# A change to a kernel

A Trainium2 kernel in raw Bass. Each change is traced through the code before it is run; then its result is given, and at the end why.

## The inputs

From the reference program:

~~~python
D_MODEL = 1024
BATCH = 1
SEQ = 256
DEPTH = 1
HEAD_DIM = 64
BLK = 128
NEG_INF = -1e30
SWA_WINDOW = 128
A_Q_HEADS = 4
A_KV_HEADS = 2
A_GROUP = A_Q_HEADS // A_KV_HEADS
A_COLS = (A_Q_HEADS + 2 * A_KV_HEADS) * HEAD_DIM
DILATED_PAIRS = ((128, 1), (512, 4), (2048, 16))
B_N_GROUPS = len(DILATED_PAIRS)
B_HEADS_PER_GROUP = 4
B_HEADS = B_N_GROUPS * B_HEADS_PER_GROUP
B_COLS = 3 * B_HEADS * HEAD_DIM
SEQ_ALIGN = BLK * max(d for _, d in DILATED_PAIRS)
C_HEADS = 8
C_NOPE = 64
C_ROPE = 32
C_V = 64
Q_LORA = 256
KV_LORA = 128
ROPE_THETA = 10000.0
C_COLS = Q_LORA + KV_LORA + C_ROPE
N_IN = A_COLS + B_COLS + C_COLS
D_MIX = A_Q_HEADS * HEAD_DIM + B_HEADS_PER_GROUP * HEAD_DIM + C_HEADS * C_V
N_BUCKETS = 32
MAX_DISTANCE = 2048
N_BIAS_HEADS = A_Q_HEADS + B_HEADS
N_GROUPS = 4
EXPERTS_PER_GROUP = 8
N_EXPERTS = N_GROUPS * EXPERTS_PER_GROUP
TOP_K = 2
D_EXPERT = 256
ROW_BLK = 256
DEEPNORM_ALPHA = (2 * DEPTH) ** 0.25
DEEPNORM_BETA = (8 * DEPTH) ** -0.25
def setup_inputs(seed=0):
    out = dict(first_inputs(seed))
    for name, value in second_inputs(seed + 1).items():
        if name != "x":
            out[name + "_2"] = value
    return out
def setup_inputs(seed=0):
    import zlib
    import numpy as np
    out = dict(_drawn_inputs(seed))
    spreads = {}
    factors = {'sinks': 7.357,
     'rel_bias': 2.99,
     'mla_q_norm': 4.641,
     'b_route_group': 4.45,
     'gqa_q_norm_2': 8.0,
     'gqa_k_norm_2': 8.0,
     'mem_norm_2': 8.0,
     'diff_lambda_2': 2.882,
     'diff_subln_2': 8.0,
     'b_route_expert': 2.982}
    for name, (base, spread) in spreads.items():
        noise = np.random.default_rng([zlib.crc32(name.encode()), seed]).standard_normal(out[name].shape)
        drawn = base * np.exp(spread * noise) if base else spread * noise
        out[name] = __import__('jax').numpy.asarray(drawn.astype(out[name].dtype))
    for name, factor in factors.items():
        out[name] = (out[name] * factor).astype(out[name].dtype)
    return out
~~~

## The kernel

This version passes the check below. Parts that the changes do not touch are left out, as marked.

~~~python
import math
from contextlib import ExitStack
import numpy as np
import concourse.bass as bass
from concourse import mybir
F32 = mybir.dt.float32
BF16 = mybir.dt.bfloat16
F32R = mybir.dt.float32r
I32 = mybir.dt.int32
ALU = mybir.AluOpType
ACT = mybir.ActivationFunctionType
X = mybir.AxisListType.X
P = 128
T = 256
D = 1024
KC = D // P
COLS = 256
# ... lines 18 to 21 left out
HD = 64
# ... lines 23 to 29 left out
BIAS_HEADS = A_HEADS + B_HEADS * B_GROUPS
VALS = 3 * P - 1
GROUPS, PER_GROUP = 4, 8
EXPERTS = GROUPS * PER_GROUP
# ... lines 34 to 37 left out
PLACES = P // AT_ONCE
BUNCHES = EXPERTS // AT_ONCE
ROUNDS = T // PLACES
ABSENT = -1024.0
LAYERS = 2
D_HEADS, G_HEADS, M_HEADS = 6, 6, 4
TILES2 = 24
V_TILES = (6, 7, 8, 16)
GATE_TILES = (9, 10, 11, 17, 18, 19, 22, 23)
LAMBDA_INIT = [0.8 - 0.6 * math.exp(-0.3 * l) for l in range(LAYERS)]
_WIDTHS = [("ident", P), ("swap", P), ("headsum", P), ("before", P), ("cos_lin", T), ("sin_lin", T),
           ("cos_ax", T), ("sin_ax", T), ("causal", P), ("cos_c", 2 * HALF), ("sin_c", 2 * HALF),
           ("places", T), ("first32", EXPERTS), ("round_from", (ROUNDS - 1) * BUNCHES)]
CONST = {}
_at = 0
for _name, _w in _WIDTHS:
# ... lines 54 to 56 left out
def constants():
# ... lines 58 to 62 left out
    c["swap"] = (partner[:, None] == p[None, :]).astype(f)
# ... lines 64 to 67 left out
    own = inv[p % 16][:, None]
    sign = np.where(p % 32 < 16, -1.0, 1.0)[:, None]
    lin = (t[None, :].astype(f) * own).astype(f)
    c["cos_lin"], c["sin_lin"] = np.cos(lin), np.sin(lin) * sign
    place = np.where((p % HD < 32)[:, None], (t // 64)[None, :], (t % 64)[None, :]).astype(f)
    ax = (place * own).astype(f)
    c["cos_ax"], c["sin_ax"] = np.cos(ax), np.sin(ax) * sign
# ... lines 75 to 77 left out
    c["cos_c"], c["sin_c"] = np.cos(ang).reshape(P, -1), np.sin(ang).reshape(P, -1)
    c["places"] = np.broadcast_to(t[None, :], (P, T))
# ... lines 80 to 82 left out
    table = np.concatenate([np.asarray(c[n], f).reshape(P, -1) for n, _ in _WIDTHS], axis=1)
# ... lines 84 to 92 left out
    for g, dil in enumerate(DILATIONS):
# ... lines 94 to 101 left out
ITEMS += [f"bunch{b}_{k}" for b in range(BUNCHES) for k in range(3 * AT_ONCE)]
LOAD_ORDER2 = [0, 1, 2, 3, 4, 7, 8, 6, 9, 10, 5, 11]
for _l in range(LAYERS):
    ITEMS += [f"in{_l}_{n}" for n in LOAD_ORDER2] + [f"out{_l}_{s}" for s in range(4)]
ITEM = {name: n for n, name in enumerate(ITEMS)}
# ... lines 107 to 112 left out
PIECES = {f"bunch{b}_{k}": 2 for b in range(BUNCHES) for k in range(GATE_UP)}
def slot_of(n):
    if n < FIRST_EXPERT:
        return n % MIXERS_RING
    return EXPERT_SLOTS[(n - FIRST_EXPERT) % EXPERT_RING] if n < FIRST2 else (n - FIRST2) % MIXERS_RING
def bunch_item(b, j):
# ... lines 119 to 125 stand in the diff
    jobs = [("xt", k) for k in range(4)] + [("bias",), ("cnat", 0), ("cnat", 1), ("vec",)]
    jobs += [("tile1", n) for n in range(4)]
    jobs += [("ct",), ("tile1", 4), ("ckt",), ("avn",), ("cq", 0, 0), ("cq", 0, 1), ("cq", 1, 0), ("cq", 1, 1)]
    jobs += [("tile1", 5)] + [("ck", k) for k in range(4)] + [("cv", 0), ("cv", 1)]
    jobs += [("tile1", 10)] + [("cqt", k) for k in range(4)] + [("tile1", 11)]
    turns.append((jobs, None))
# ... lines 132 to 136 left out
    for n, s in enumerate(steps):
# ... lines 138 to 143 left out
    jobs = [("y1", s, tt) for s, tt in Y_ORDER]
    jobs += [("mv", 0, 0), ("mv", 0, 1)]
    jobs += [("x1t", k) for k in range(4)] + [("logit",), ("logitT",), ("mv", 1, 0), ("mv", 1, 1), ("rank",)]
    turns.append((jobs, None))
    turns.append(([], "experts"))
    for l in range(LAYERS):
        jobs = [("xt2", l, tt, half) for tt in range(2) for half in range(2)]
        for n in range(6):
            jobs.append(("tile2", l, n))
            if n >= 1:
                jobs.append(("swap", l, n - 1))
        turns.append((jobs, None))
# ... lines 156 to 158 left out
        before, behind = ([[] for _ in range(len(steps) + 2)] for _ in range(2))
        before[0].append(("swap", l, 5))
        for n, own in enumerate(tiles):
            for t in own:
                if 12 <= t <= 15:
                    behind[n + 1].append(("hsq", l, t))
                    before[n + 2].append(("swap", l, t))
                if t in V_TILES:
                    behind[n + 1].append(("vn", l, t))
        for n in range(3):
            behind[6 + 2 * n].append(("hso", l, n))
        for n, s in enumerate(steps):
            turns.append((before[n] + [("tile2", l, t) for t in tiles[n]] + behind[n], s))
        turns += [([], None), ([], None)]
# ... lines 173 to 179 stand in the diff
    return sum(BY_DVE[m] == BY_DVE[n] for m in range(n + 1))
STEPS = [s for _, s in TURNS if isinstance(s, tuple)]
STEP = {s: n for n, s in enumerate(STEPS)}
S_JOBS = {"A": 1, "B": 3, "C": 1, "D": 2, "G": 1, "M": 1}
T_JOBS = {"A": 1, "B": 3, "C": 1, "D": 1, "G": 1, "M": 1}
# ... lines 185 to 190 left out
def outputs_together():
    groups = []
    for n, (kind, l, h) in enumerate(STEPS):
# ... lines 194 to 199 left out
OUT_OF = {n: g for g, steps in enumerate(OUTS) for n in steps}
# ... lines 201 to 204 left out
LONG = ("tile1", "bv", "mk", "tile2")
S_OWNER = [n for n, s in enumerate(STEPS) for _ in range(S_JOBS[s[0]])]
def item_of(job):
    kind = job[0]
# ... lines 209 to 215 left out
    if kind == "y1":
        return [f"w_out{job[1]}"]
    if kind in ("mk", "mv"):
        return [f"mem_{kind[1]}{job[1]}"]
    if kind == "tile2":
        return [f"in{job[1]}_{job[2] // 2}"]
    if kind == "y2":
        return [f"out{job[1]}_{job[2]}"]
    return []
LAST_JOB = {}
for _n, _job in enumerate(JOBS):
# ... lines 227 to 230 left out
OF_TILES, OF_ITEMS = ("tile1", "tile2"), ("bv", "y1", "y2")
SPLITS = []
for _job in JOBS:
# ... lines 234 to 236 left out
SPLIT = {what: n for n, what in enumerate(SPLITS)}
UNIT_OWNER = [n for n, what in enumerate(SPLITS) for _ in range(1 if what[0] in OF_TILES else 2)]
def units_before(split):
    return UNIT_OWNER.index(split)
def users(split):
    what = SPLITS[split]
    return [JOB[what]] if what[0] in OF_TILES else [JOB[what + (tt,)] for tt in range(2)]
def freed_by(split):
    before = [UNIT_OWNER[u - UNITS] for u, owner in enumerate(UNIT_OWNER) if owner == split and u >= UNITS]
# ... lines 246 to 249 left out
OPENING = [SPLIT[("tile1", 0)]] + [SPLIT[("tile2", l, 0)] for l in range(LAYERS)]
# ... lines 251 to 266 left out
X_PARTS = [[(ALL, slice(4 * half, 4 * half + 4), ALL) for half in range(2)]] + [
# ... lines 268 to 270 left out
MIX_PARTS = [[(4, 8), (0, 3), (3, 4)]] + [[(0, 7), (7, 8)]] * LAYERS
# ... lines 272 to 275 left out
def build(nc, ins, out):
    ctx = ExitStack()
    with ctx:
        def sb(name, shape, dt=F32):
            return ctx.enter_context(nc.sbuf_tensor(name, shape, dt))
        def sem(name):
            return ctx.enter_context(nc.semaphore(name))
# ... lines 283 to 299 left out
        bias = sb("bias", [P, BIAS_HEADS * T])
# ... lines 301 to 308 left out
        router_w = sb("router_w", [P, KC * (GROUPS + EXPERTS)])
# ... lines 310 to 314 left out
        def c_(name):
            a, b = CONST[name]
            return const[:, a:b]
        ident, swap, headsum, before = c_("ident"), c_("swap"), c_("headsum"), c_("before")
# ... lines 319 to 339 left out
        tile3 = tiles[:, :].rearrange("p (n t) -> p n t", n=TILES2)
# ... lines 341 to 343 left out
        bias3 = bias[:, :].rearrange("p (h t) -> p h t", h=BIAS_HEADS)
# ... lines 345 to 348 left out
        post_row = bias[:, 0:2048].rearrange("p (n d) -> p n d", n=2)
# ... lines 350 to 355 left out
        w_uq = bias[:, 1024:2560].rearrange("p (k n) -> p k n", k=2)
        w_ukv = bias[:, 2560:3584]
# ... lines 358 to 373 left out
        beyond_ring = {12: bias[:, 2048:4096], 13: probsT[:, :], 14: mixT[:, :], 15: xT[:, :], 16: k_c[:, :]}
# ... lines 375 to 396 left out
        sub_g = col(2)
        stats4 = ln_stats.rearrange("p (t c s) -> p t c s", t=2, c=2)
        mv3 = ln_mv.rearrange("p (t s) -> p t s", t=2)
        bucket_sb, rel_sb = probsT[0:N_BUCKETS, 0:VALS + 1], probsT[0:N_BUCKETS, 384:384 + BIAS_HEADS]
        unseen_sb, bias_sb = probsT[0:BIAS_HEADS, 512:512 + VALS], probsT[0:BIAS_HEADS, 1024:1024 + VALS]
# ... lines 402 to 407 stand in the diff
        def exp_tile(n):
            m = GATE_TILES.index(n)
            return k_c[:, T * m:T * m + T]
        rt = [0]
        def rcol(n):
# ... lines 413 to 421 left out
        chosen, gates, rank = rcol(64), rcol(64), rcol(64)
# ... lines 423 to 425 left out
        rank3 = rank.rearrange("p (t e) -> p t e", t=2)
# ... lines 427 to 431 left out
        loaded = [sem(f"loaded{s}") for s in range(EXPERT_RING)]
        x_in, const_in, vec_in, small_in = sem("x_in"), sem("const_in"), sem("vec_in"), sem("small_in")
        const_rest_in = sem("const_rest_in")
        ln1_in, ln2_in, post_in = sem("ln1_in"), sem("ln2_in"), sem("post_in")
        table_in, bias_out, bias_in, mem_in = sem("table_in"), sem("bias_out"), sem("bias_in"), sem("mem_in")
        bias_b_in = sem("bias_b_in")
        p_ready = sem("p_ready")
        p_act, p_dve = sem("p_act"), sem("p_dve")
        setup = sem("setup")
        c_sums, c_rstd, c_scaled = sem("c_sums"), sem("c_rstd"), sem("c_scaled")
        qc_roped, kc_roped = sem("qc_roped"), sem("kc_roped")
        scores, maxed, exped = sem("scores"), sem("maxed"), sem("exped")
        normed, turned, turned_out = sem("normed"), sem("turned"), sem("turned_out")
        o_ready, o_out = sem("o_ready"), sem("o_out")
        mem_sum, mem_scaled = sem("mem_sum"), sem("mem_scaled")
        ln_var, ln_rstd, ln_done = sem("ln_var"), sem("ln_rstd"), sem("ln_done")
        route_dif, route_exp, route_m, route_x = sem("route_dif"), sem("route_exp"), sem("route_m"), sem("route_x")
        chosen_done, routed = sem("chosen_done"), sem("routed")
        placed, gathered_ready, gathered_out = sem("placed"), sem("gathered_ready"), sem("gathered_out")
        back_ready, back_out = sem("back_ready"), sem("back_out")
        gu_half = sem("gu_half")
        gu_ready, gate_exped, hidden_done = sem("gu_ready"), sem("gate_exped"), sem("hidden_done")
        hT_ready, hT_out = sem("hT_ready"), sem("hT_out")
        y_ready, y0_out, y1_out, summed = sem("y_ready"), sem("y0_out"), sem("y1_out"), sem("summed")
        more_in, more_down_in, more_used = sem("more_in"), sem("more_down_in"), sem("more_used")
        moe_done = sem("moe_done")
        x_scaled = sem("x_scaled")
# ... lines 459 to 464 stand in the diff
        highs, lows = sem("highs"), sem("lows")
        x_highs, x_lows, mix_highs, mix_lows = sem("x_highs"), sem("x_lows"), sem("mix_highs"), sem("mix_lows")
# ... lines 467 to 474 stand in the diff
        def hsq_nth(l, n):
            order = [j[2] for j in JOBS if j[0] == "hsq" and j[1] == l]
            return l * len(order) + order.index(n) + 1
        block = ctx.enter_context(nc.Block())
        @block.sync
        def _(sp):
            def source(name):
# ... lines 482 to 492 left out
                if name[:2] == "b_":
                    at = A_COLS + 768 * "qkv".index(name[2]) + 256 * int(name[3])
# ... lines 495 to 498 left out
                if name[:4] == "mem_":
                    at = 256 * "kv".index(name[4])
# ... lines 501 to 515 left out
            def free_for_experts(n):
# ... lines 517 to 533 left out
                elif k == 15:
                    sp.wait_ge(p_ready, JOB[("logit",)] + 1)
                elif k == 16:
                    sp.wait_ge(p_ready, JOB[("mv", 1, 1)] + 1)
                else:
                    sp.wait_ge(p_ready, JOB[("y1", 3, 1)] + 1)
# ... lines 540 to 544 left out
            def load_expert(n):
# ... lines 546 to 548 left out
                to = expert_slot(n)
                if j < GATE_UP:
                    half = j // AT_ONCE
                    for m, name in enumerate(("w_expert_gate", "w_expert_up")):
# ... lines 553 to 560 left out
            for n in range(FIRST_EXPERT):
# ... lines 562 to 564 left out
                if n == 2:
                    sp.dma_start(const[:, P:N_CONST], ins["const_table"][:, P:N_CONST]).then_inc(const_rest_in, 16)
                    sp.wait_ge(p_dve, taken(JOB[("bias",)]))
# ... lines 568 to 609 left out
        def _(pool):
# ... lines 611 to 633 left out
            pool.wait_ge(p_ready, JOB[("cv", 1)] + 1)
            pool.dma_start(bias3[:, A_HEADS:BIAS_HEADS, :], shifted_rows(A_HEADS, BIAS_HEADS - A_HEADS)
                           ).then_inc(bias_b_in, 16)
            pool.wait_ge(p_ready, JOB[("mt", 3)] + 1)
            for n, name in enumerate(("ln1_g", "ln1_b")):
                pool.dma_start(ln_row[:, n, :], ins[name][0].partition_broadcast(P)).then_inc(ln1_in, 16)
            pool.wait_ge(ln_done, 2)
            for n, name in enumerate(("ln2_g", "ln2_b")):
                pool.dma_start(ln_row[:, n, :], ins[name][0].partition_broadcast(P)).then_inc(ln2_in, 16)
# ... lines 643 to 648 stand in the diff
                pe.wait_ge(loaded[slot_of(ITEM[name])], all_loaded(ITEM[name]))
            def product(dst, left, right, first, last):
                pe.matmul(dst, left[0], right[0], start=first, stop=False)
                pe.matmul(dst, left[0], right[1], start=False, stop=False)
                return pe.matmul(dst, left[1], right[0], start=False, stop=last)
# ... lines 654 to 662 left out
            def natural_product(dst, job, low, order, waits):
                pe.wait_ge(lows, SPLIT[job[:-1]] + 1)
                w = split_of(SPLIT[job[:-1]])
                own = slice(P * job[-1], P * job[-1] + P)
                for k in order:
                    if k in waits:
                        pe.wait_ge(mix_lows, waits[k])
                    mm = product(dst[:, 0:COLS], (a_high3[:, k, own], low[:, k, own]), [a[:, k, :] for a in w],
                                 k == order[0], k == order[-1])
                return mm
            def output_product(dst, job, phase):
                order = [k for a, b in MIX_PARTS[phase] for k in range(a, b)]
                waits = {a: mix_part(phase, n) for n, (a, b) in enumerate(MIX_PARTS[phase])}
                return natural_product(dst, job, mix_low3, order, waits if job[-2:] == (0, 0) else {})
            def from_act(job):
                pe.wait_ge(p_act, taken(JOB[job]))
            def from_dve(job):
                pe.wait_ge(p_dve, taken(JOB[job]))
# ... lines 681 to 691 left out
            def run(job, j):
                kind = job[0]
                dst = bank(6 + j % 2)
                if j >= 2:
                    if BY_DVE[j - 2]:
                        pe.wait_ge(p_dve, taken(j - 2))
                    else:
                        pe.wait_ge(p_act, taken(j - 2))
# ... lines 700 to 710 left out
                elif kind == "bias":
# ... lines 712 to 714 left out
                elif kind == "cnat":
                    from_act(("xt", 3))
# ... lines 717 to 721 left out
                elif kind == "avn":
                    from_act(("tile1", 3))
                    for tt in range(2):
                        mm = pe.transpose(dst[:, P * tt:P * tt + P], tile3[:, 3, P * tt:P * tt + P], ident)
# ... lines 726 to 738 left out
                elif kind == "cq":
                    from_act(("ct",))
# ... lines 741 to 745 left out
                elif kind == "ck":
                    from_act(("ckt",))
# ... lines 748 to 752 left out
                elif kind == "cv":
                    from_act(("ckt",))
# ... lines 755 to 766 left out
                elif kind == "y1":
# ... lines 768 to 771 left out
                elif kind == "mk":
                    l, n = job[1:]
                    from_act(("mt", 3))
# ... lines 775 to 784 left out
                elif kind == "logit":
                    from_act(("x1t", 3))
# ... lines 787 to 790 left out
                elif kind == "logitT":
                    from_dve(("logit",))
# ... lines 793 to 796 left out
                elif kind == "rank":
# ... lines 798 to 804 left out
                elif kind == "xt2":
# ... lines 806 to 809 left out
                                       diagonal[:, P * tt:P * tt + P], start=True, stop=True)
                elif kind == "tile2":
                    mm = turned_product(dst, job, job[1] + 1)
                elif kind == "vn":
                    l, n = job[1:]
# ... lines 815 to 824 stand in the diff
                elif kind == "hso":
                    l, n = job[1:]
                    pe.wait_ge(o_squared, 3 * l + n + 1)
                    mm = pe.matmul(dst[:, 0:T], headsum, sq_tile(n), start=True, stop=True)
                elif kind == "y2":
# ... lines 830 to 839 left out
            def run_scores(step):
                kind, l, h = STEPS[step]
                n = s_first(step)
                if kind == "A":
                    for tile in (h % 2, 2):
                        from_act(("tile1", tile))
                    base = HD * (h // 2)
                    q, k = tile3[base:base + HD, h % 2, :], tile3[base:base + HD, 2, :]
# ... lines 848 to 850 left out
                elif kind == "C":
                    from_act(("cqt", 3))
# ... lines 853 to 860 left out
                elif kind == "B":
                    for g in range(B_GROUPS):
                        from_act(("tile1", 10 + 2 * g + 1))
                    base = HD * (h % 2)
                    def qk(g):
                        return (tile3[base:base + HD, 4 + 2 * g + h // 2, :],
                                tile3[base:base + HD, 10 + 2 * g + h // 2, :])
# ... lines 868 to 880 left out
                elif kind == "D":
                    pe.wait_ge(roped, max(rope_nth(l, h // 2), rope_nth(l, 3 + h // 2)))
                    banks = [s_bank(n), s_bank(n + 1)]
                    for tt in range(2):
                        for m in range(2):
                            base = HD * (h % 2) + 32 * m
                            q, k = tile3[base:base + 32, h // 2, :], tile3[base:base + 32, 3 + h // 2, :]
# ... lines 888 to 891 left out
                elif h % 2 == 0:
                    if kind == "G":
                        pe.wait_ge(k_copied, l + 1)
                    else:
                        from_act(("tile2", l, 20 + h // 2))
                    two = []
                    for m in range(2):
                        rows = slice(HD * m, HD * m + HD)
                        if kind == "G":
                            own = 15 if m == (h + m) // 3 else 16
                            two.append((s_bank(n + m), tile3[rows, 12 + h // 2, :], tile3[rows, own, :]))
# ... lines 903 to 1024 left out
            def more_bunch(n):
# ... lines 1026 to 1029 left out
                for e in range(AT_ONCE):
                    pe.wait_ge(more_in, n * (32 * AT_ONCE) + 32 * (e + 1))
                    for m, w in enumerate((more_g, more_u)):
# ... lines 1033 to 1058 left out
            def experts():
                pe.wait_ge(p_act, taken(JOB[("mv", 1, 1)]))
                pe.wait_ge(p_dve, taken(JOB[("rank",)]))
# ... lines 1062 to 1098 left out
            out_due = None
            for jobs, what in TURNS:
                if what in STEP:
                    step = STEP[what]
                    run_scores(step)
# ... lines 1104 to 1109 stand in the diff
                        run_out(out_due)
                        out_due = None
                if out_due is not None:
                    run_out(out_due)
                    out_due = None
# ... lines 1115 to 1119 left out
                elif jobs == []:
# ... lines 1121 to 1128 left out
        def _(act):
            chain = [0]
            def link(ins_):
                chain[0] += 1
                ins_.then_inc(act_chain, 1)
                act.wait_ge(act_chain, chain[0])
# ... lines 1135 to 1138 left out
            def take(job, j):
# ... lines 1140 to 1144 left out
                elif kind in ("xt", "x1t"):
                    k = job[1]
                    to = xT_1 if kind == "xt" else xT3
                    op = act.activation(to[:, 2 * k:2 * k + 2, :], src.rearrange("p (c t) -> p c t", c=2), ACT.Copy)
                elif kind == "cnat":
                    op = act.activation(c_nat[:, job[1], :], src[:, 0:C_COLS], ACT.Copy)
                elif kind == "tile1":
                    n = job[1]
                    q = n < 2 or 4 <= n < 10
                    op = act.activation(tile3[:, n, :], src[:, 0:T], ACT.Copy, scale=(HD ** -0.5 if q else 1.0))
# ... lines 1155 to 1194 left out
                elif kind == "tile2":
                    l, n = job[1:]
                    if 12 <= n <= 15:
                        act.activation(sq_tile(n), src[:, 0:T], ACT.Square).then_inc(squared, 1)
# ... lines 1199 to 1218 left out
                op.then_inc(p_act, 1)
            def gate_sigmoid(l, n):
                e = exp_tile(n)
                act.wait_ge(p_act, taken(JOB[("tile2", l, n)]))
                link(act.activation(e, e, ACT.Ln, bias=1.0))
                act.activation(e, e, ACT.Exp, scale=-1.0).then_inc(sigmoid, 1)
            def exps(step):
# ... lines 1226 to 1255 left out
                else:
                    s = bank(b0 % 3)
                    for tt in range(2):
                        op = act.activation(pr[:, T * tt:T * tt + T], s[:, T * tt:T * tt + T], ACT.Exp,
                                            bias=n_[:, tt:tt + 1], scale=HD ** -0.5, accum_out=s_[:, tt:tt + 1])
# ... lines 1261 to 1281 left out
            def layer_stats(n, tt):
                act.wait_ge(ln_var, 2 * n + tt + 1)
                inverse_root(ln_rs[:, tt:tt + 1], mv3[:, tt, 1:2], bias=eps5).then_inc(ln_rstd, 1)
# ... lines 1285 to 1299 left out
            def x_high(phase, part):
                if phase == 0:
                    act.wait_ge(p_act, taken(JOB[("xt", 3)]))
                else:
                    act.wait_ge(p_dve, taken(JOB[("xt2", phase - 1, part // 2, part % 2)]))
                own = X_PARTS[phase][part]
                act.activation(a_high3[own], (xT3 if phase else xT_1)[own], ACT.Copy).then_inc(x_highs, 1)
            def mix_high(phase, part):
                if part == 0:
                    act.wait_ge(p_ready, max(users(SPLIT[("y1", 0) if phase == 0 else ("y2", phase - 1, 0)] - 1)) + 1)
# ... lines 1310 to 1312 left out
                own = slice(*MIX_PARTS[phase][part])
                act.activation(a_high3[:, own, :], mix3[:, own, :], ACT.Copy).then_inc(mix_highs, 1)
# ... lines 1315 to 1320 left out
            def gathered_part(i, half, to):
                act.wait_ge(gathered_ready, 2 * i + half + 1)
                act.activation(to[:, 4 * half:4 * half + 4, :], bank(4 + half).rearrange("p (k s) -> p k s", k=4), ACT.Copy
# ... lines 1324 to 1368 left out
            for jobs, what in TURNS:
                if what in STEP:
                    step = STEP[what]
                    exps(step)
                    out_due = due_out(step) if STEPS[step - 2][0] == "D" else None
                    if what == ("C", 0, 0):
                        memory()
                    if what == ("B", 0, 2):
# ... lines 1377 to 1382 stand in the diff
                        for tt in range(2):
                            start_layer(0, tt)
                    if job == ("xt2", 1, 0, 0):
                        start_layer(1, 1)
                    if job[0] == "xt2":
# ... lines 1388 to 1391 left out
                    if not BY_DVE[j]:
# ... lines 1393 to 1402 left out
                        if job == ("tile2", 0, 3):
                            act.wait_ge(lam_sum, 1)
                            act.activation(lam_e, lam_s, ACT.Exp).then_inc(lam_exp, 1)
                    elif job[:2] == ("y1", 3):
                        layer_stats(0, job[2])
                    elif job[0] == "logitT":
# ... lines 1409 to 1412 left out
                    if job[0] == "tile2" and job[2] in GATE_TILES:
# ... lines 1414 to 1423 left out
                elif what is not None:
# ... lines 1425 to 1429 left out
                    if what[0] in "DG" and STEP[what] - STEP[("D", what[1], 0)] in (4, 6, 8):
                        n = (STEP[what] - STEP[("D", what[1], 0)]) // 2 - 2
                        act.wait_ge(o_out, OUT_OF[STEP[("D", what[1], 2 * n)]] + 1)
                        act.activation(sq_tile(n), mix3[:, n, :], ACT.Square).then_inc(o_squared, 1)
                elif jobs == []:
# ... lines 1435 to 1446 left out
        def _(dve):
            chain = [0]
            def link(ins_):
                chain[0] += 1
                ins_.then_inc(dve_chain, 1)
                dve.wait_ge(dve_chain, chain[0])
            def rope4(dst1, dst2, cos, sin, t, last=None):
                t1, t2, t3, t4 = t
                dve.tensor_tensor(t1, dst1, cos, ALU.mult)
                dve.tensor_tensor(t2, dst2, sin, ALU.mult)
                dve.tensor_tensor(t3, dst1, sin, ALU.mult)
                link(dve.tensor_tensor(t4, dst2, cos, ALU.mult))
# ... lines 1459 to 1468 left out
            def rms(dst, src, n, junk, eps):
                link(dve.tensor_tensor_reduce(out=junk, in0=src, in1=src, scale=1.0, scalar=0.0,
                                              op0=ALU.mult, op1=ALU.add, accum_out=dst))
                return dve.tensor_scalar(dst, dst, 1.0 / n, eps, ALU.mult, ALU.add)
            def lambda_sums():
# ... lines 1474 to 1477 left out
                for l in range(LAYERS):
                    op = dve.tensor_reduce(lam_s[:, 2 * l:2 * l + 2], lp[:, l, :, 0, :], X, ALU.add)
                op.then_inc(lam_sum, 1)
            def latent_sums():
                dve.wait_ge(p_act, taken(JOB[("cnat", 1)]))
# ... lines 1483 to 1489 left out
            def latent_norm():
# ... lines 1491 to 1502 left out
                rope4(c_nat[:, :, a:a + HALF], c_nat[:, :, a + HALF:a + 2 * HALF],
                      c_("cos_c").rearrange("p (t n) -> p t n", t=2), c_("sin_c").rearrange("p (t n) -> p t n", t=2),
                      t).then_inc(kc_roped, 1)
            def latent_rope():
                dve.wait_ge(p_act, taken(JOB[("cq", 1, 1)]))
                for tt in range(2):
                    q = qc_nat[:, tt, :].rearrange("p (h n) -> p h n", h=C_HEADS)
                    a, b = (c_(n)[:, HALF * tt:HALF * tt + HALF].unsqueeze(1).to_broadcast([P, C_HEADS, HALF])
# ... lines 1511 to 1516 left out
            def take(job, j):
# ... lines 1518 to 1520 left out
                if kind == "bias":
                    dve.wait_ge(table_in, 48)
                    dve.tensor_tensor(bias_sb, src[0:BIAS_HEADS, 0:VALS], unseen_sb, ALU.add).then_inc(p_dve, 1)
                elif kind == "y1":
                    s, tt = job[1:]
                    xs = x2[:, tt, 256 * s:256 * s + 256]
                    dve.scalar_tensor_tensor(xs, xs, ALPHA, src[:, 0:256], ALU.mult, ALU.add).then_inc(p_dve, 1)
                elif kind == "logit":
                    n = GROUPS + EXPERTS
                    dve.tensor_scalar(logitT_sb[0:n, :], src[0:n, 0:T], route_b[0:n, :], None, ALU.add
                                      ).then_inc(p_dve, 1)
                elif kind == "logitT":
                    dve.tensor_copy(lg, src[:, 0:72].rearrange("p (t n) -> p t n", t=2)).then_inc(p_dve, 1)
                elif kind == "xt2":
                    l, tt, half = job[1:]
                    g = vecs[:, 8 * l + 4 * half:8 * l + 4 * half + 4].unsqueeze(2).to_broadcast([P, 4, P])
                    dve.tensor_tensor(xT3[:, 4 * half:4 * half + 4, P * tt:P * tt + P],
                                      src.rearrange("p (c t) -> p c t", c=4), g, ALU.mult).then_inc(p_dve, 1)
                elif kind == "rank":
                    e = EXPERTS
                    link(dve.tensor_tensor(rank, src[:, 0:2 * e], chosen, ALU.mult))
                    link(dve.tensor_scalar(e_sc, chosen, -ABSENT, ABSENT, ALU.mult, ALU.add))
# ... lines 1543 to 1567 stand in the diff
                link(dve.tensor_copy(tile3[0:HD, 16, :], tile3[HD:P, 15, :]))
                dve.tensor_copy(tile3[HD:P, 16, :], tile3[0:HD, 15, :]).then_inc(k_copied, 1)
            def maxes(step):
                kind, l, h = STEPS[step]
                par = step % 2
# ... lines 1573 to 1577 left out
                def biased(dst, s, b, m):
                    return dve.tensor_tensor_reduce(out=dst, in0=s, in1=b, scale=1.0, scalar=LOW, op0=ALU.add,
# ... lines 1580 to 1619 left out
            def norms(step):
# ... lines 1621 to 1626 left out
                if kind == "A":
                    link(dve.tensor_tensor(s_[:, 0:2], s_[:, 0:2], sink_e[:, 2 * par:2 * par + 2], ALU.add))
                link(dve.reciprocal(s_[:, 0:w], s_[:, 0:w]))
                if kind == "D":
# ... lines 1631 to 1635 left out
                    for tt in range(2):
                        op = dve.scalar_tensor_tensor(pr[:, T * tt:T * tt + T], pr[:, 512 + T * tt:512 + T * tt + T],
                                                      s_[:, 2 + tt:3 + tt], pr[:, T * tt:T * tt + T],
                                                      ALU.mult, ALU.add)
# ... lines 1640 to 1644 left out
            def outs(group):
# ... lines 1646 to 1650 left out
                if kind in "GM":
# ... lines 1652 to 1655 left out
                    dve.tensor_tensor(mix3[rows, chunk, :], src, tile3[rows, n, :], ALU.mult).then_inc(o_out, 1)
# ... lines 1657 to 1675 left out
            def first_of(one, score, best, values3, n):
                def wide(a):
                    return a.unsqueeze(2).to_broadcast([P, 2, n])
                order = c_("first32")[:, EXPERTS - n:EXPERTS].unsqueeze(1).to_broadcast([P, 2, n])
# ... lines 1680 to 1685 left out
            def route():
                dve.memset(ones, 1.0)
                dve.wait_ge(p_dve, taken(JOB[("logitT",)]))
# ... lines 1689 to 1706 left out
                dve.tensor_tensor(chosen, e_one1, e_one2, ALU.add).then_inc(chosen_done, 1)
# ... lines 1708 to 1720 left out
            def more_rounds():
                dve.wait_ge(p_dve, taken(JOB[("rank",)]))
# ... lines 1723 to 1740 left out
            def places(g, r, then):
# ... lines 1742 to 1757 left out
            def back_copy(i, to):
                dve.wait_ge(back_ready, i + 1)
                dve.tensor_copy(to, bank(7)[:, 0:256]).then_inc(back_out, 1)
# ... lines 1761 to 1815 left out
            def low(n):
                dve.wait_ge(highs, n + 1)
                w_h, w_l = split_like_raw(n)
                dve.tensor_tensor(w_l, raw_of(n), as_f32(w_h), ALU.subtract).then_inc(lows, 1)
            def x_low_part(phase, part):
                dve.wait_ge(x_highs, x_part(phase, part))
                own = X_PARTS[phase][part]
                dve.tensor_tensor(x_low3[own], (xT3 if phase else xT_1)[own], as_f32(a_high3[own]), ALU.subtract
                                  ).then_inc(x_lows, 1)
            def mix_low_part(phase, part):
                dve.wait_ge(mix_highs, mix_part(phase, part))
                own = slice(*MIX_PARTS[phase][part])
                dve.tensor_tensor(mix_low3[:, own, :], mix3[:, own, :], as_f32(a_high3[:, own, :]), ALU.subtract
                                  ).then_inc(mix_lows, 1)
            def silu(l, n):
                dve.wait_ge(sigmoid, silu_nth(l, n))
                tl = tile3[:, n, :]
                dve.tensor_tensor(tl, tl, exp_tile(n), ALU.mult).then_inc(gate_silu, 1)
                if n in GATE_TILES[1:3]:
                    gate(l, GATE_TILES.index(n))
            def sub_norm(l, n):
                dve.wait_ge(p_act, taken(JOB[("hso", l, n)]))
                dve.scalar_tensor_tensor(mix3[:, n, :], mix3[:, n, :], sub_g[:, l:l + 1], sq_tile(n),
# ... lines 1839 to 1841 left out
            def gate(l, c):
                dve.wait_ge(gate_silu, silu_nth(l, GATE_TILES[c]))
                dve.wait_ge(sub_done, 3 * l + c + 1)
                dve.tensor_tensor(mix3[:, c, :], mix3[:, c, :], tile3[:, GATE_TILES[c], :], ALU.mult
                                  ).then_inc(gated, 1)
            def gained(l, m, tt):
                if (m, tt) == (0, 0):
                    dve.wait_ge(post_in, 32)
                dve.wait_ge(p_act, taken(JOB[("y2", l, m, tt)]))
                own = slice(COLS * m, COLS * m + COLS)
                return dve.tensor_tensor(y_nat[:, tt, own], y_nat[:, tt, own], post_row[:, l, own], ALU.mult)
            def end_layer(l, tt):
                dve.wait_ge(p_act, taken(JOB[("y2", l, 3, tt)]))
                dve.tensor_reduce(y_ms[:, tt:tt + 1], y_sq[:, 4 * tt:4 * tt + 4], X, ALU.add).then_inc(y_sum, 1)
                link(gained(l, 3, tt))
                dve.wait_ge(y_rstd, 2 * l + tt + 1)
                dve.scalar_tensor_tensor(x2[:, tt, :], y_nat[:, tt, :], y_rs[:, tt:tt + 1], x2[:, tt, :],
                                         ALU.mult, ALU.add).then_inc(x_done, 1)
            j = step = drained = 0
            subs_due, gates_due, lows_due, lows_now = [], [], [], []
            out_due = None
            for jobs, what in TURNS:
                if what in STEP:
# ... lines 1865 to 1877 left out
                    subs_due, gates_due, lows_now, lows_due = [], [], lows_due, []
                    if not jobs or jobs[0][0] != "swap":
                        for n in lows_now:
                            low(n)
                        lows_now = []
                    if what == ("B", 0, 3):
                        mix_low_part(0, 0)
                    if what[0] == "D" and what[2] == 4:
# ... lines 1886 to 1891 stand in the diff
                        dve.wait_ge(const_rest_in, 16)
                        dve.tensor_copy(causal_b[:, :], c_("causal")).then_inc(setup, 1)
                    if what is None:
                        for n in lows_due:
                            low(n)
# ... lines 1897 to 1906 left out
                    if job[0] == "xt2" and job[3] == 1:
# ... lines 1908 to 1915 left out
                    if job[:2] == ("y1", 3):
                        dve.wait_ge(p_dve, taken(j))
# ... lines 1918 to 1920 left out
                    if job == ("logitT",):
                        route()
                    if job[0] == "tile2" and job[2] in GATE_TILES:
                        gates_due.append(job[1:])
                    if job == ("tile2", 0, 3):
# ... lines 1926 to 1928 left out
                        for l in range(LAYERS):
                            dve.tensor_scalar(neg_lam[:, l:l + 1], neg_lam[:, l:l + 1], -LAMBDA_INIT[l], None, ALU.add)
# ... lines 1931 to 1940 left out
                    for n in lows_now:
                        low(n)
                    lows_now = []
# ... lines 1944 to 1951 left out
                elif what is None and jobs == []:
# ... lines 1953 to 1983 left out
~~~

## The check

Each version is built for the chip and then run in the instruction-level simulator with its race detector on. The run must end, and the outputs must be finite and agree with the reference within bounds. A version can fail by a data race, a semaphore race, a deadlock, NaN or inf, wrong values, a read of memory that it has not written, or a refusal by the build. The simulator fills memory that was never written with NaN and refuses most reads of bytes that still belong to an earlier tile. The race detector takes semaphore waits and drains, with what follows from them, as order. Queue order serves between TensorE's matmuls and transposes, except in the row-tile case below; on another engine it does not order a compute instruction's write after an earlier compute instruction's read, whatever the distance. It also counts as data races, when nothing orders them, two engines on one PSUM bank and 32-partition quadrant, reads included; two matmuls from different row tiles of one tiling mode into one bank and quadrant; and two Pool instructions in which different Q7 cores both read or both write the same 16 partitions, the cores being counted from each operand's start partition. A wait on an engine's compute instruction covers its earlier compute instructions. Most reads of SBUF or PSUM bytes last written under another tensor's name are refused, padding included.

## Change 1, to the kernel above

~~~diff
--- before.py
+++ after.py
@@ -119,7 +119,7 @@
     return FIRST_EXPERT + PER_BUNCH * b + j
 def all_loaded(n):
     return 16 * sum(PIECES.get(ITEMS[m], 1) for m in range(n + 1) if slot_of(m) == slot_of(n))
-TAKEN_BY_DVE = ("bias", "xt2", "y1", "logit", "logitT", "rank", "swap")
+TAKEN_BY_DVE = ("bias", "xt2", "y1", "logit", "logitT", "rank")
 Y_ORDER = ((0, 0), (0, 1), (1, 0), (1, 1), (2, 0), (3, 0), (2, 1), (3, 1))
 def schedule():
     turns = []
@@ -173,7 +173,8 @@
         turns.append(([("y2", l, s, tt) for s, tt in Y_ORDER], None))
     return turns
 TURNS = schedule()
-JOBS = [job for jobs, _ in TURNS for job in jobs]
+JOBS = [job for jobs, _ in TURNS for job in jobs if job[0] != "swap"]
+ROPES = [job[1:] for jobs, _ in TURNS for job in jobs if job[0] == "swap"]
 JOB = {job: n for n, job in enumerate(JOBS)}
 BY_DVE = [job[0] in TAKEN_BY_DVE for job in JOBS]
 def taken(n):
@@ -402,6 +403,7 @@
         rope_s = q_c[:, 0:512]
         mem_junk = q_c[:, 0:D]
         rope_a = q_c[:, 7 * T:8 * T]
+        partners = [router_w[:, 0:T], c_("places")]
         def sq_tile(n):
             m = n - 12 if n >= 12 else 4 + n
             return q_c[:, T * m:T * m + T]
@@ -459,6 +461,7 @@
         y_sum, y_rstd, x_done = sem("y_sum"), sem("y_rstd"), sem("x_done")
         lam_sum, lam_exp = sem("lam_sum"), sem("lam_exp")
         sigmoid = sem("sigmoid")
+        swapped = [sem(f"swapped{m}") for m in range(2)]
         roped, squared, gate_silu, gated = sem("roped"), sem("squared"), sem("gate_silu"), sem("gated")
         o_squared, sub_done, k_copied = sem("o_squared"), sem("sub_done"), sem("k_copied")
         router_in, latent_in = sem("router_in"), sem("latent_in")
@@ -467,8 +470,7 @@
         act_chain, dve_chain, moe_chain = sem("act_chain"), sem("dve_chain"), sem("moe_chain")
         stored = sem("stored")
         def rope_nth(l, n):
-            order = [j[2] for j in JOBS if j[0] == "swap" and j[1] == l]
-            return l * len(order) + order.index(n) + 1
+            return ROPES.index((l, n)) + 1
         def silu_nth(l, n):
             order = [j[2] for j in JOBS if j[0] == "tile2" and j[1] == l and j[2] in GATE_TILES]
             return l * len(order) + order.index(n) + 1
@@ -643,6 +645,13 @@
             for n in range(LAYERS):
                 pool.dma_start(post_row[:, n, :], ins["post_norm_2"][n].partition_broadcast(P)
                                ).then_inc(post_in, 16)
+            for n, (l, t) in enumerate(ROPES):
+                pool.wait_ge(p_act, taken(JOB[("tile2", l, t)]))
+                if n >= 2:
+                    pool.wait_ge(roped, n - 1)
+                to, own = (a.rearrange("(b m q) t -> m b q t", m=2, q=16) for a in (partners[n % 2], tile3[:, t, :]))
+                for m in range(2):
+                    pool.dma_start(to[m], own[1 - m]).then_inc(swapped[n % 2], 16)
         @block.tensor
         def _(pe):
             def arrived(name):
@@ -815,10 +824,6 @@
                     from_act(("tile2", l, n))
                     for tt in range(2):
                         mm = pe.transpose(dst[:, P * tt:P * tt + P], tile3[:, n, P * tt:P * tt + P], ident)
-                elif kind == "swap":
-                    l, n = job[1:]
-                    from_act(("tile2", l, n))
-                    mm = pe.matmul(dst[:, 0:T], swap, tile3[:, n, :], start=True, stop=True)
                 elif kind == "hsq":
                     pe.wait_ge(squared, hsq_nth(*job[1:]))
                     mm = pe.matmul(dst[:, 0:T], headsum, sq_tile(job[2]), start=True, stop=True)
@@ -1104,6 +1109,8 @@
                     out_due = due_out(step)
                     drained = 0
                 for job in jobs:
+                    if job[0] == "swap":
+                        continue
                     run(job, j)
                     j += 1
                     if out_due is not None and job[0] in LONG:
@@ -1377,6 +1384,8 @@
                         mix_high(0, 0)
                     drained = 0
                 for job in jobs:
+                    if job[0] == "swap":
+                        continue
                     for n in SPLIT_AT.get(j, ()):
                         high(n)
                     if job == ("xt2", 0, 0, 0):
@@ -1543,25 +1552,21 @@
                     link(dve.tensor_tensor(rank, rank, e_sc, ALU.add))
                     dve.tensor_reduce(cnt_b, src[:, 2 * e:3 * e].rearrange("p (b e) -> p b e", b=BUNCHES), X, ALU.max
                                       ).then_inc(p_dve, 1)
-                elif kind == "swap":
-                    l, n = job[1:]
-                    cos, sin = (("cos_lin", "sin_lin") if n < 6 else ("cos_ax", "sin_ax"))
-                    tl = tile3[:, n, :]
-                    if n >= 12:
-                        dve.wait_ge(p_act, taken(JOB[("hsq", l, n)]))
-                    else:
-                        dve.wait_ge(p_act, taken(JOB[("tile2", l, n)]))
-                    if rope_nth(l, n) > 1:
-                        dve.wait_ge(roped, rope_nth(l, n) - 1)
-                    link(dve.tensor_tensor(rope_a, src[:, 0:T], c_(sin), ALU.mult))
-                    op = dve.tensor_tensor(tl, tl, c_(cos), ALU.mult)
-                    op.then_inc(p_dve, 1)
-                    dve.wait_ge(p_dve, taken(j))
-                    op = dve.tensor_tensor(tl, tl, rope_a, ALU.add)
-                    if n >= 12:
-                        link(op)
-                        op = dve.tensor_tensor(tl, tl, sq_tile(n), ALU.mult)
-                    op.then_inc(roped, 1)
+            def rope(l, n):
+                cos, sin = (("cos_lin", "sin_lin") if n < 6 else ("cos_ax", "sin_ax"))
+                tl = tile3[:, n, :]
+                m = rope_nth(l, n)
+                if m > 1:
+                    dve.wait_ge(roped, m - 1)
+                dve.wait_ge(swapped[(m - 1) % 2], 32 * ((m + 1) // 2))
+                dve.tensor_tensor(rope_a, partners[(m - 1) % 2], c_(sin), ALU.mult)
+                link(dve.tensor_tensor(tl, tl, c_(cos), ALU.mult))
+                op = dve.tensor_tensor(tl, tl, rope_a, ALU.add)
+                if n >= 12:
+                    dve.wait_ge(p_act, taken(JOB[("hsq", l, n)]))
+                    link(op)
+                    op = dve.tensor_tensor(tl, tl, sq_tile(n), ALU.mult)
+                op.then_inc(roped, 1)
             def exchange(l):
                 dve.wait_ge(roped, rope_nth(l, 15))
                 dve.wait_ge(p_act, taken(JOB[("vn", l, 16)]))
@@ -1886,6 +1891,12 @@
                         exchange(what[1])
                     drained = 0
                 for job in jobs:
+                    if job[0] == "swap":
+                        rope(*job[1:])
+                        for n in lows_now:
+                            low(n)
+                        lows_now = []
+                        continue
                     if job == ("cnat", 0):
                         for half in range(2):
                             x_low_part(0, half)
~~~

### Trace

1. Hunks in order.
- `TAKEN_BY_DVE` loses "swap".
- `JOBS` drops swap jobs and the new `ROPES` lists them as `(l, t)`. Job indices and bank parity `6 + j % 2` shift behind the first swap, and so do the `taken` counts of DVE's jobs.
- `partners` names two landing buffers, `router_w[:, 0:T]` and `c_("places")`.
- Two semaphores `swapped[0..1]` appear.
- `rope_nth` is now an index into `ROPES`.
- The Pool queue gains two DMAs per rope, from `tile3[:, t, :]` into a partner.
- The PE swap matmul goes.
- The PE and ACT loops skip swap entries.
- The DVE swap branch becomes `rope(l, n)`.
- The DVE loop calls `rope`, then the pending lows, then `continue`.

2. Does the job numbering stay coherent? `JOB`, `BY_DVE` and `taken` are all built from the filtered `JOBS`. PE and ACT skip without advancing `j`, and DVE's `continue` does the same. A bank waits for the taker of `j - 2` on the right counter. The helpers in the left-out lines 251 to 266 cannot be checked, but the tables shown use `JOBS`/`JOB` consistently.

3. Does `rope_nth` keep its numbers? Each layer has ropes 0 to 5 and 12 to 15, ten in all. The old value was `l * 10 + index + 1`. `ROPES` lists layer 0's ten and then layer 1's ten, so `ROPES.index((l, n)) + 1` gives the same values, 1 to 20. The D scores and `exchange` therefore wait for what they did before.

4. Is the partner exchange the right permutation? `sign` flips at `p % 32 < 16`, so a half is 16 partitions. With `(b m q)`, m=2, q=16, b is 4, and `to[m]` receives `own[1 - m]`: logically 0–15 takes 16–31, and so on. The definition of `partner` is left out, but the split matches `sign`. As logic it is sound; the addressing is examined in step 9.

5. Semaphore counts. Rope m (from 1) uses `swapped[(m - 1) % 2]` and waits `32 * ((m + 1) // 2)`.
- m=1: 32 on sem 0. m=2: 32 on sem 1. m=3: 64 on sem 0. m=20: 320 on sem 1.
- Each rope adds two increments of 16, so ten ropes per semaphore end at 320.
- Could the next user's increments fill an earlier wait? Pool n=2 waits `roped >= 1`, which follows rope 1's wait of 32. At n=19 it waits 18, rope 18 being the previous user of that buffer. The two DMAs sharing a semaphore are always awaited together, so no partial count is consumed.

6. Reuse and ordering of buffers.
- Landing buffer: DVE's read of `partners` precedes the op that increments `roped`, and Pool waits for it.
- Source tile: ACT's write increments `p_act`, and Pool waits `taken(JOB[("tile2", l, t)])`. DVE writes `tl` only after both DMAs of that rope have completed.
- `rope_a` is rewritten after `roped >= m - 1`. The add's two producers precede `link` on the second, and a wait on an engine's compute instruction covers its earlier compute instructions, so the add reads finished values.
- `rope_a` is q_c columns 7T to 8T; `sq_tile` gives slots 0 to 3 for 12 to 15 and 4 to 6 for 0 to 2, so there is no overlap.
- `router_w` is read by the logit work, and `places` appears to belong to the routing. The first Pool DMA waits for layer 0's tile 0, which depends on DVE's `xt2` and thus on the end of the expert phase. Any reader in left-out lines cannot be excluded, but none is printed.

7. Can Pool be stuck or DVE cycle? The line numbers leave nothing hidden between the `ln2_in` DMAs and the `post_row` loop, so Pool's last earlier wait is `ln_done >= 2`, before the experts. Then it takes ropes in turn order. Swap 0 follows tile 1 and needs only tile 0. Swap 5 stands in `before[0]`, after the turn holding tile 5. For 12 to 15 the swap stands in `before[n + 2]`, with hsq in `behind[n + 1]`, one turn earlier. The lows placed after the first rope are needed only by later tile2 jobs, so no cycle appears.

8. Is the late hsq wait safe? The first `tl * cos` now precedes it, but hsq reads `sq_tile`, not the tile. The last multiply follows `wait_ge(p_act, taken(JOB[("hsq", l, n)]))`. The operands are SBUF fp32 starting at partition 0, legal for VectorE.

9. What does the DMA really address? `own` has dims m, b, q, t. After `own[1 - m]` the pattern is b: step 32 rows, count 4; q: step one row, count 16; t: step 1, count 256. No merge of b and q is possible, since 16 rows are not 32. So dim 1 steps whole partitions on the SBUF side. The Trainium skill's "DMA: Bandwidth & Descriptors" states that such a pattern builds and runs but mis-addresses: the DGE takes the partition from dim 0 only, and later steps run inside that partition's row. The exception there, a destination walked through a shape register, does not describe these plain `dma_start` calls.

10. Follow rope 1, m=0, under that rule. The source starts at partition 16 of `tiles`, whose row is 24 * 256 = 6144 floats, 24576 bytes. q=0 reads tile 0 in partition 16. q=1 starts 24576 bytes later in the same partition, past the end of the tensor's row. q=10 is 245760 bytes on, beyond the 229376 active bytes of a partition. The destination in `router_w`, with rows of 288 floats, likewise runs on into neighbours, leaving most partner partitions without swapped data. Every one of the forty DMAs has this form.

11. Could this instead be taken flatly? The SBUF page notes that an access pattern's flat indexing reads such a step as a move to another partition. If the simulator resolves the DMA that way, steps 3 to 8 leave nothing wrong and the version passes. If the builder checks the pattern, it refuses; the cited rule says it builds. Following the chip, the first effect is a read outside the tile.

12. Weighing: numbering, counts, reuse and order all close. One fault remains, the partition step in dim q of `to[m]` and `own[1 - m]`, present on every schedule. The forecast is a read outside `tiles` at the first partner DMA, with a pass as the main alternative if the simulator uses flat addressing.

Verdict before the run: it reads memory that it has not written, or goes out of bounds (chance of passing: 42 in 100).

### Result

The version was refused by the build.

~~~text
AssertionError: Cannot rearrange SBTensorHandle or PSumTensorHandle across different partitions
  line 1992, in kernel: build(nc, args, out)
  line 611, in build: @block.gpsimd
  line 652, in _: to, own = (a.rearrange("(b m q) t -> m b q t", m=2, q=16) for a in (partners[n % 2], tile3[:, t, :]))
  line 652, in <genexpr>: to, own = (a.rearrange("(b m q) t -> m b q t", m=2, q=16) for a in (partners[n % 2], tile3[:, t, :]))
~~~

## Trying a fix

Step 9 of the trace found the partition step in the views of `partners[n % 2]` and `tile3[:, t, :]`. The message at line 652 is the build refusing that `rearrange` of `(b m q)` "across different partitions", before any DMA exists. A repair needs DMAs over plain ranges of 16 partitions, with the count that `rope` awaits raised to match.

~~~diff
--- before.py
+++ after.py
@@ -650,7 +650,7 @@
                 if n >= 2:
                     pool.wait_ge(roped, n - 1)
-                to, own = (a.rearrange("(b m q) t -> m b q t", m=2, q=16) for a in (partners[n % 2], tile3[:, t, :]))
-                for m in range(2):
-                    pool.dma_start(to[m], own[1 - m]).then_inc(swapped[n % 2], 16)
+                for a in range(0, P, 16):
+                    b = a ^ 16
+                    pool.dma_start(partners[n % 2][a:a + 16, :], tile3[b:b + 16, t, :]).then_inc(swapped[n % 2], 16)
         @block.tensor
         def _(pe):
@@ -1559,5 +1559,5 @@
                 if m > 1:
                     dve.wait_ge(roped, m - 1)
-                dve.wait_ge(swapped[(m - 1) % 2], 32 * ((m + 1) // 2))
+                dve.wait_ge(swapped[(m - 1) % 2], P * ((m + 1) // 2))
                 dve.tensor_tensor(rope_a, partners[(m - 1) % 2], c_(sin), ALU.mult)
                 link(dve.tensor_tensor(tl, tl, c_(cos), ALU.mult))
~~~

Each rope now has eight DMAs, every one a plain slice of 16 partitions, and together they fill all 128 rows of the partner. Eight increments of 16 make 128 per rope, and ten ropes per semaphore end at 1280, which matches the new wait. Reuse still follows `roped`. The remaining risks are left-out readers of `router_w` or `places`, the left-out definition of `partner`, and left-out waits that counted on the swap jobs. They look smaller than the chance of a pass. Chance of passing: 77 in 100.

The patched version passed the check.

The pass bears out eight DMAs over plain 16-partition slices, awaited at 128 per rope; the patched version was not run on a chip. The patch cures the fault: the refused `rearrange` is gone. The swap stays off TensorE, both landing buffers stay in use, and only the two-DMA form is given up. "before any DMA exists" is too wide: Pool's earlier `pool.dma_start` calls, the `post_row` ones among them, were already traced; the rope DMAs were not.

## Why change 1 failed

The deciding rule comes from the message: `rearrange` on an SBUF or PSUM handle may not split the partition axis and move a part of it. The DMA page's related rule, that partitions come from dim 0 only, says that such a view builds and runs; here the builder stops earlier. Before the change, the matmul with `swap` crossed partitions and needed no such view.

On a chip. The build refuses this version, so no program exists and nothing reaches a chip.

The trace in hindsight. Step 9 found the right expression and the right geometry, but took from the DMA page that such a pattern "builds and runs". Step 11 raised the refusal and dropped it with "the cited rule says it builds", so step 12 and the verdict forecast a read outside `tiles`, with a pass as the main alternative. Whether `rearrange` itself accepts an SBUF view split on its first axis was never asked separately from what a DMA would do with the result.

The printed code gave a warning. Every printed rearrange of an on-chip buffer, such as `tiles[:, :].rearrange("p (n t) -> p n t", n=TILES2)`, keeps `p` whole and in front. The new pattern alone splits it. That is a hint, not proof, since the condition that the assertion tests is not printed.

Step 10's addresses describe accesses that were never built, so no run tested them. Step 4's "As logic it is sound" holds for the permutation: the patched version makes the same exchange with `b = a ^ 16` and passes. The runs showed no second fault behind the refusal.

To carry over. When a change views an SBUF or PSUM tensor with `rearrange`, ask first what the pattern does to the partition axis. This builder refused one that splits the axis and moves a part to the front, before any question of how a DMA would address it; the printed patterns that leave the axis whole and leading were accepted.
